# A change to a kernel

A Trainium2 kernel in raw Bass. Each change is traced through the code before it is run; then its result is given, and at the end why.

## The inputs

From the reference program:

~~~python
D_MODEL = 1024
BATCH = 1
SEQ = 256
DEPTH = 2
GRID_W = 64
MEM_LEN = 256
HEAD_DIM = 64
DA_HEADS = 4
DA_VDIM = 2 * HEAD_DIM
DA_QK = DA_HEADS * 2 * HEAD_DIM
DA_V = DA_HEADS * DA_VDIM
Q_BLOCK = 128
NA_HEADS = 8
NA_W = NA_HEADS * HEAD_DIM
NA_WIN_ROWS = 8
NA_WIN_COLS = 16
NA_QCOLS = 16
NA_KCOLS = 32
SC_W = 512
SC_K = 3
N_BRANCH = 3
BRANCH_W = 512
IN_SPLITS = (DA_QK, DA_QK, DA_V, NA_W, NA_W, NA_W, SC_W, SC_W, SC_W, N_BRANCH * D_MODEL)
IN_COLS = 7680
XA_HEADS = 4
XA_DIM = D_MODEL // XA_HEADS
D_FF = 2816
FFN_K = 3
ROPE_THETA = 10000.0
LN_EPS = 1e-5
D_MIX = D_MODEL
POOL_WIDTH = D_MIX // 4
POOL_WINDOWS = (2, 4, 8, 16)
POOL_GROUP = POOL_WIDTH // len(POOL_WINDOWS)
MOBA_WIDTH = D_MIX // 4
MOBA_HEADS = MOBA_WIDTH // HEAD_DIM
MOBA_BLOCK = 256
MOBA_TOPK = 3
MOBA_QCHUNK = 32
DIL_WIDTH = D_MIX // 4
DIL_HEADS = DIL_WIDTH // HEAD_DIM
DILATIONS = ((128, 1), (512, 4), (2048, 16))
CONV_WIDTH = D_MIX - POOL_WIDTH - MOBA_WIDTH - DIL_WIDTH
CONV_KERNEL = 31
def setup_inputs(seed=0):
    out = dict(first_inputs(seed))
    for name, value in second_inputs(seed + 1).items():
        if name != "x":
            out[name + "_2"] = value
    return out
def setup_inputs(seed=0):
    import zlib
    import numpy as np
    out = dict(_drawn_inputs(seed))
    spreads = {}
    factors = {'lam_q1': 6.622,
     'lam_q2': 4.96,
     'lam_k2': 7.276,
     'subln_g': 24.818,
     'rpb': 38.629,
     'ffn_conv_b': 8.0,
     'conv_b_2': 6.724,
     'conv_ln_b_2': 8.0}
    for name, (base, spread) in spreads.items():
        noise = np.random.default_rng([zlib.crc32(name.encode()), seed]).standard_normal(out[name].shape)
        drawn = base * np.exp(spread * noise) if base else spread * noise
        out[name] = __import__('jax').numpy.asarray(drawn.astype(out[name].dtype))
    for name, factor in factors.items():
        out[name] = (out[name] * factor).astype(out[name].dtype)
    return out
~~~

## The kernel

This version passes the check below. Parts that the changes do not touch are left out, as marked.

~~~python
import math
from contextlib import ExitStack
import numpy as np
import concourse.bass as bass
from concourse import mybir
P = 128
S = 256
D = 1024
KT = D // P
NB = KT // 2
DEPTH = 2
FF = 2816
# ... lines 13 to 20 left out
MIXER = ("cg", "ca", "qm", "km", "qd", "kd", "up", "vm", "vd")
TRI = P + S
MIXER_BANKS = {"cg": "acc0", "ca": "acc1", "qm": "acc2", "qm turned": "acc0", "km": "acc3", "km turned": "acc1",
               "qd": "acc2", "qd turned": "acc3", "kd": "acc0", "kd turned": "acc1", "up": "acc1", "vm": "acc2",
               "heads 0": "acc2", "heads 1": "acc1", "vd": "acc0", "heads 2": "out", "heads 3": "out"}
LNS = 3
# ... lines 27 to 54 left out
NC2 = 4 * 512 + 2 * TRI
class Signal:
    def __init__(self, sem, steps):
        self.sem = sem
        self.value = {k: n + 1 for n, k in enumerate(steps)}
    def at(self, key):
        return self.value[key]
class Bank:
    def __init__(self):
        self.reader = None
    def claim(self, pe, signal, key):
        if self.reader is not None:
            pe.wait_ge(self.reader[0].sem, self.reader[0].at(self.reader[1]))
        self.reader = (signal, key)
def plan():
    chunks, heads, steps = [], [], {}
    def add(kind, role, l, j=0, **more):
        chunks.append(dict(kind=kind, role=role, l=l, j=j, c=len(chunks), **more))
        return len(chunks) - 1
    def at(pos, *step):
# ... lines 75 to 80 stand in the diff
            todo.setdefault(pos, []).append(step)
# ... lines 82 to 92 stand in the diff
            at(add("F", "dk", l, j) + 2, "rot", chunks[-1])
            add("T", "va", l, j)
        for j in range(2):
            add("F", "qb", l, j)
            add("F", "kb", l, j)
            add("T", "vb", l, j)
        for j in range(2):
            add("F", "gc", l, j)
            c = add("F", "hc", l, j)
            add("F", "gb", l, j)
            at(c + 2, "short", (l, j))
            at(c + 4, "yc", (l, j))
        for half in range(2):
            for b in range(3):
                for j in range(2):
                    add("F", "gate", l, j, half=half, b=b)
            for b in range(3):
# ... lines 110 to 130 stand in the diff
                if j == 0:
                    chunks[c]["norm"] = norm
                add("F", "fg", l, j)
            for k in {FG - 2: (), FG - 1: (FG - 3, FG - 2)}.get(j, (j - 1,)) if j else ():
                add("O", "fo", l, k)
        norm += 1
        chunks[-1]["ends"] = norm
        for j in range(4):
            head("diff", j, base + 4 + 2 * j, True)
        for j in range(8):
            head("win", j, base + 12 + j, j % 2 == 1)
        for j in range(4):
# ... lines 143 to 149 stand in the diff
        for f in range(2):
            for j in range(FG + 1):
                if j < FG:
                    c = add("F", "sg", l, j, f=f)
                    if j == 0:
                        chunks[c]["norm"] = norm
                    add("F", "su", l, j, f=f)
# ... lines 157 to 159 left out
            chunks[-1]["ends"] = norm
            if l == DEPTH and f == 0:
                for n in range(3):
                    steps.setdefault(chunks[0]["part2"] + 3 + 2 * n, []).append(("trig", l, n))
# ... lines 164 to 166 left out
            for r, k in (("cg", "F"), ("ca", "F"), ("qm", "F"), ("km", "F"),
                         ("qd", "F"), ("kd", "F"), ("up", "T"), ("vm", "T"), ("vd", "T")):
# ... lines 169 to 173 left out
            chunks[-1]["ends"] = norm
    products = [c for c in chunks if c["kind"] != "M"]
    for n, c in enumerate(products):
        c["p"] = n
    return chunks, products, heads, steps, norm
def kernel_program(nc, xT, memT, consts, consts2, pos, par1, par2, bias, W, out):
    chunks, products, heads, steps, LAST = plan()
    END1 = 3 * DEPTH
    ctx = ExitStack()
    with ctx:
        def sb(name, shape, dt=F32, where=ctx):
            return where.enter_context(nc.sbuf_tensor(name, shape, dt))
        def sem(name):
            return ctx.enter_context(nc.semaphore(name))
        landing = ExitStack()
        raw = sb("raw", [P, RAW_RING, CH], where=landing)
        landing.close()
        wlo = sb("wlo", [P, RAW_RING, CH], F32R)
        whi = sb("whi", [P, HI_RING, CH], F32R)
        x = sb("x", [P, KT, S])
        _lead = sb("lead", [P, 48])
        xh = sb("xh", [P, KT, S], F32R)
        xl = sb("xl", [P, KT, S], F32R)
# ... lines 197 to 208 left out
        lnreg = ExitStack()
        sq = sb("sq", [P, 2, 512], where=lnreg)
        acc = sb("acc", [P, 512], where=lnreg)
        cen = sb("cen", [P, 2, 512], where=lnreg)
        lnreg.close()
        logit = sb("logit", [P, 2, 2, S])
        ew = sb("ew", [P, 4, S])
# ... lines 216 to 255 stand in the diff
        _skip4 = sb("skip_mem", [P, 24 * 256], where=oxs)
# ... lines 257 to 263 stand in the diff
        fth = sb("fth", [P, 512], where=ff)
        fp = sb("fp", [P, 512], where=ff)
# ... lines 266 to 282 stand in the diff
        yc2 = sb("yc2", [P, 2, S], where=ff)
        _lead_z = sb("lead_z", [P, 96], where=ff)
        zh = sb("zh", [P, KT, S], F32R, ff)
        zl = sb("zl", [P, KT, S], F32R, ff)
        ff.close()
# ... lines 288 to 298 left out
        poolm = cc[:, 0:2048].rearrange("p (t g s) -> p t g s", t=2, g=4)
        biasc = cc[:, 2048:2048 + 2 * TRI].rearrange("p (b s) -> p b s", b=2)
# ... lines 301 to 304 left out
        for c in chunks:
# ... lines 306 to 313 left out
            elif c["kind"] in ("F", "T"):
# ... lines 315 to 322 left out
            for name, what, *_ in steps.get(c["c"], []):
# ... lines 324 to 326 left out
                if name == "mix" and c["kind"] in ("F", "T"):
                    mix_bank[what["n"]] = (f"acc{turn % 4}", accM[:, turn % 4, :])
                    turn += 1
                elif name == "mix":
# ... lines 331 to 334 left out
        for c in chunks:
            for name, what, *more in steps.get(c["c"], []):
                key = what["n"] if isinstance(what, dict) and "n" in what else what["c"] if isinstance(what, dict) \
                    else what
                stage.setdefault(name, []).append(key)
# ... lines 340 to 344 left out
        def await_split(engine, c):
            engine.wait_ge(split_lo.sem, split_lo.at(c))
        used = sig("used", [c["c"] for c in products if "ends" not in c])
        ACT_TAKES = ("dq", "dk", "va", "qb", "kb", "vb", "gb", "gc", "gate", "xk", "xv", "xq", "fu", "fg")
# ... lines 349 to 351 left out
        def finished(c):
            return (obank, (c["ends"], NB - 1)) if "ends" in c else (used, c["c"])
        def await_chunk(engine, c):
            signal, key = finished(c)
            engine.wait_ge(signal.sem, signal.at(key))
# ... lines 357 to 363 left out
        def gain(n, k):
            if n == END1 + 1:
                return c0[:, C0["first_g"][0] + k:C0["first_g"][0] + k + 1]
            return col("norm_g", ((n - END1 - 1) % 3) * KT + k, 1, P2)
        def taker(c):
            if c["role"] in MIXER:
# ... lines 370 to 375 stand in the diff
        obank = sig("obank", [(n, b) for n in ended for b in range(NB)])
        resid = sig("resid", [(n, b) for n in ended for b in range(NB)])
        squared = sig("squared", [(n, b) for n in norms for b in range(NB)])
# ... lines 379 to 405 left out
        for c in chunks:
            for name, what, *_ in steps.get(c["c"], []):
                if (name == "scores" and what["kind"] == "diff") or (name == "mix" and what["kind"] != "diff"):
# ... lines 409 to 417 left out
        mixed = sig("mixed", stage["mix"])
        oscaled = sig("oscaled", stage["mix"])
        o2 = sig("o2", [n for n in stage["mix"] if hs[n]["kind"] == "diff"])
        omean = sig("omean", [n for n in stage["mix"] if hs[n]["kind"] == "diff"])
        oroot = sig("oroot", [n for n in stage["mix"] if hs[n]["kind"] == "diff"])
        backed = sig("backed", stage["back"])
        back_hi = sig("back_hi", stage["back"])
        back_lo = sig("back_lo", stage["back"])
# ... lines 426 to 445 left out
        mix_moved = sig("mix_moved", [(l, r) for l in L2 for r in ("up", "vm", "vd")])
# ... lines 447 to 481 left out
        by_role = {}
        for c in chunks:
            by_role.setdefault((c["role"], c["l"]), []).append(c)
        part2_from = by_role["sg", DEPTH][0]["c"]
# ... lines 486 to 506 left out
        def lead(pos):
            return pos + LEAD - 1 if pos < len(chunks) and "ends" in chunks[pos] else pos + LEAD
        def layer_of(c):
            return c["l"] % DEPTH
        def unpack(t, c):
            v = t[:, hi_slot(c) if t is whi else raw_slot(c), :]
# ... lines 513 to 516 left out
            return v.rearrange("p (k n) -> p k n", k=KT)
# ... lines 518 to 534 left out
        def _(sp):
# ... lines 536 to 539 left out
            for c in chunks:
                r = raw_slot(c)
                if c["c"] >= RAW_RING:
                    old = chunks[c["c"] - RAW_RING]
                    if old["kind"] == "M":
                        await_split(sp, old["c"])
                    else:
                        await_chunk(sp, old)
                src = memT if c["kind"] == "M" else W[c["p"]]
                sp.dma_start(raw[:, r, :], src).then_inc(landed[r], 16)
                for n in wins:
                    if c["c"] == by_role["dq", hs[n]["l"]][0]["c"] + 12 + hs[n]["j"]:
# ... lines 552 to 560 left out
        def _(pool):
# ... lines 562 to 571 left out
            def norm(n):
# ... lines 573 to 580 left out
                if n == LNS:
                    pool.wait_ge(xnew.sem, xnew.at((n, NB - 1)))
                    pool.dma_start(par[:, 0:NP1], par1[1]).then_inc(par_in, 16)
                if n == END1 - 1:
                    last = by_role["xo", DEPTH - 1][-1]
                    await_chunk(pool, last)
                    pool.dma_start(cc[:, :], consts2).then_inc(cc_in, 16)
# ... lines 588 to 595 left out
            for c in chunks:
                for name, what, *more in steps.get(c["c"], []):
                    if name == "mix" and what["kind"] == "diff":
                        pool.wait_ge(omean.sem, omean.at(what["n"]))
                        nc.gpsimd.tensor_tensor(ort, oms, mhalf, ALU.pow).then_inc(oroot.sem, 1)
                    if name == "short":
                        pool.wait_ge(short_summed.sem, short_summed.at(what))
                        pool.wait_ge(act_took.sem, act_took.at(by_role["gb", what[0]][what[1]]["c"]))
                        nc.gpsimd.tensor_tensor(cv[:, :, :], cv[:, :, :], gbv[:, :, :], ALU.mult)\
# ... lines 605 to 608 left out
                if "ends" in c:
                    norm(c["ends"])
                    if c["ends"] == END1:
                        norm(END1 + 1)
        @block.scalar
        def _(act):
            BEFORE_SPLIT = ("scores", "rot", "back", "mix", "yc", "lam")
            def split(c):
                n = c["c"]
                act.wait_ge(landed[raw_slot(c)], 16 * (n // RAW_RING + 1))
                if c["kind"] == "M":
                    act.wait_ge(used.sem, used.at(c["after"]))
# ... lines 621 to 627 left out
            def split_at(pos):
                while splits[0] <= min(pos, len(chunks) - 1):
                    splits[0] += 1
                    split(chunks[splits[0] - 1])
# ... lines 632 to 643 left out
            def norm(n, between=None, late=None):
# ... lines 645 to 649 left out
                        if b >= 1:
                            square(n, b - 1)
                    square(n, NB - 1)
                else:
# ... lines 654 to 660 stand in the diff
                if n == 0:
                    act.wait_ge(c0_in, 16)
                elif n == LAST:
                    pass
                else:
                    act.wait_ge(par_in, 16 * (1 + (n > LNS)))
                if late:
                    late()
                for b in range(NB):
                    act.wait_ge(centred.sem, centred.at((n, b)))
                    for m in range(2):
# ... lines 672 to 676 left out
                        else:
                            if n == 0:
                                g, bb = (c0[:, C0[q][0] + k:C0[q][0] + k + 1] for q in ("emb_g", "emb_b"))
                            else:
                                g, bb = (col(q, ((n - 1) % 3) * KT + k) for q in ("ln_g", "ln_b"))
                            ins = nc.scalar.activation(x[:, k, :], src, ACT.Identity, bias=bb, scale=g)
                    ins.then_inc(xnew.sem, 1)
                    if n in fed:
                        act.wait_ge(xnew.sem, xnew.at((n, b)))
                        nc.scalar.activation(xh[:, 2 * b:2 * b + 2, :], x[:, 2 * b:2 * b + 2, :], ACT.Copy)\
                            .then_inc(xhi.sem, 1)
# ... lines 688 to 694 stand in the diff
                nc.scalar.activation(dst, bank_ap, ACT.Copy).then_inc(act_took.sem, 1)
            def take(c, pos):
                r, j, l = c["role"], c["j"], c["l"]
                if "ends" in c:
                    if c["role"] == "sd" and c["f"] == 0:
# ... lines 700 to 706 stand in the diff
                src = banks_of[c["c"]] if c["kind"] not in ("O", "M") else None
                pair = src.rearrange("p (m s) -> p m s", m=2) if c["kind"] in ("F", "T") else None
                if r in ("dq", "dk"):
                    if j == 1:
                        act.wait_ge(roped.sem, roped.at(by_role[r, l][0]["c"]))
                    copy_out(rraw[:, (r == "dk") * 1, :], c, src)
                elif r in ("va", "vb"):
                    copy_out((va if r == "va" else vb)[:, :, j * S:(j + 1) * S], c, pair)
                elif r in ("qb", "kb"):
                    copy_out((qb if r == "qb" else kb)[:, 2 * j:2 * j + 2, :], c, pair)
                elif r in ("gb", "gc"):
                    if j == 1 and r == "gb":
                        act.wait_ge(yc_sum.sem, yc_sum.at((l, 0)))
                    if j == 1 and r == "gc":
                        act.wait_ge(dve_took.sem, dve_took.at(by_role["hc", l][0]["c"]))
                    copy_out((gbv if r == "gb" else gcv)[:, :, :], c, pair)
                elif r == "gate":
                    if c["half"] == 1:
                        old = [b for b in by_role["branch", l] if b["half"] == 0 and b["b"] == c["b"]][0]
                        act.wait_ge(dve_took.sem, dve_took.at(old["c"]))
                    act.wait_ge(used.sem, used.at(c["c"]))
                    nc.scalar.activation(gates[:, c["b"], 2 * j:2 * j + 2, :], pair, ACT.Tanh, scale=0.5)\
                        .then_inc(act_took.sem, 1)
                elif r == "branch" and c["b"] == 2:
                    key = (layer_of(c), c["half"])
                    act.wait_ge(merged.sem, merged.at(key))
                    nc.scalar.activation(mh[:, 4 * c["half"]:4 * c["half"] + 4, :], macc[:, :, :], ACT.Copy,
                                         scale=0.5).then_inc(merged_hi.sem, 1)
                elif r == "xk":
                    copy_out(kx[:, 2 * j:2 * j + 2, :], c, pair)
                elif r == "xv":
                    copy_out(vx[:, :, j * S:(j + 1) * S], c, pair)
                elif r == "xq":
# ... lines 740 to 742 left out
                elif r == "fg":
                    copy_out(fgp[:, j % 2, :, 1:S + 1], c, pair)
                    split_at(lead(pos))
# ... lines 746 to 749 left out
                elif r == "sg":
                    if j == 0:
                        split_at(lead(pos) - 1)
                    act.wait_ge(dve_took.sem, dve_took.at(c["c"]))
                    nc.scalar.activation(fth[:, :], fa[:, :], ACT.Tanh, scale=0.5).then_inc(f_tanh.sem, 1)
                elif r == "su":
                    if j:
                        split_at(lead(pos))
                        hidden(c)
                    else:
                        hidden(c)
                        split_at(lead(pos))
                    return True
                return False
            def hidden(c):
                j = c["j"]
                if (j >= 2):
                    down = by_role["fo" if c["role"] == "fg" else "sd", c["l"]]
# ... lines 768 to 772 left out
            def step(name, what, part=0):
                if name == "yc":
                    j = what[1]
                    act.wait_ge(yc_sum.sem, yc_sum.at(what))
                    nc.scalar.activation(yh[:, 2, 2 * j:2 * j + 2, :], cv[:, :, :], ACT.Copy)\
# ... lines 778 to 781 left out
                elif name == "scores":
                    n, kind = what["n"], what["kind"]
                    scale = 0.125 if kind == "diff" else 1.0 if kind != "xa" else 0.0625
# ... lines 785 to 787 left out
                    for i in range(4 if kind == "diff" else 2):
                        if kind == "diff":
                            src = scoreP[:, i // 2, (i % 2) * S:(i % 2 + 1) * S]
                        elif kind == "xa":
# ... lines 792 to 802 left out
                elif name == "mix" and what["kind"] == "diff":
# ... lines 804 to 810 left out
                elif name == "back":
                    n, kind, j = what["n"], what["kind"], what["j"]
                    act.wait_ge(backed.sem, backed.at(n))
                    if kind == "xa":
# ... lines 815 to 821 left out
                elif name == "trig" and part == 2:
                    act.wait_ge(angled, 1)
                    nc.scalar.activation(cs2[:, :, :], angle[:, :, :], ACT.Sin).then_inc(tabled, 1)
            def move_tokens(c):
# ... lines 826 to 829 left out
                for t in range(2):
                    dst = up[:, t, :] if r == "up" else v2[:, t, (r == "vd") * S:(r == "vd") * S + S]
# ... lines 832 to 851 left out
            def keep_pool(l):
                act.wait_ge(pool_done.sem, pool_done.at(l))
                nc.scalar.activation(pooled[:, :, :].rearrange("p a b -> p (a b)"), outP[:, :], ACT.Copy)\
# ... lines 855 to 880 left out
            def mixer(l):
# ... lines 882 to 887 left out
                split_next(m["up"])
# ... lines 889 to 895 left out
                move_tokens(m["up"])
# ... lines 897 to 924 left out
            norm(0, late=lambda: split_at(0))
            split_at(LEAD - 1)
            for c in chunks:
# ... lines 928 to 934 left out
                for name, what, *more in steps.get(pos, []):
                    if name not in BEFORE_SPLIT and not split_done:
                        split_at(lead(pos))
                        split_done = True
                    step(name, what, *more)
                if not split_done:
                    split_at(lead(pos))
            take(chunks[-1], len(chunks))
        @block.tensor
        def _(pe):
# ... lines 945 to 951 left out
            def norm_stats(n):
                outB.claim(pe, varied, n)
                if n <= END1:
                    turnB.claim(pe, ysums, n)
                    for k in range(KT):
                        if k % 2 == 0:
                            await_x(pe, n, k // 2)
                        ins = mm(turnP[:, 0:S], ones[:, :], x[:, k, :], k == 0, k == KT - 1)
                    ins.then_inc(ystats.sem, 1)
                for signal, key, src in ((summed, (n, NB - 2), accq), (squared, (n, NB - 1), sq[:, (NB - 1) % 2, :])):
                    pe.wait_ge(signal.sem, signal.at(key))
                    for h in range(2):
                        ins = mm(outP[:, 0:S], ones[:, :], src[:, h * S:(h + 1) * S], signal is summed and h == 0,
                                 signal is squared and h == 1)
# ... lines 966 to 978 left out
            def product(c, hooks, k0=0, k1=KT):
                r, kind = c["role"], c["kind"]
                if kind == "M":
                    return
                if k0 == 0:
                    await_split(pe, c["c"])
                hi, lo = unpack(whi, c), unpack(wlo, c)
                a_hi, a_lo = (mh, ml) if r == "mo" else (oh, ol) if r == "xo" else (zh, zl) if r == "wo" \
                    else (memh, meml) if r in ("xk", "xv") else (xh, xl)
# ... lines 988 to 995 stand in the diff
                    dst = banks_of[c["c"]]
                    for k in range(k0, k1):
                        for fn in hooks.get(k, []):
                            fn()
                        if c.get("norm") is not None and k % 2 == 0:
                            xlo = xlo2 if c["norm"] > END1 else xlo1 if k else xlo0
                            pe.wait_ge(xlo.sem, xlo.at((c["norm"], k // 2)))
                        for m in range(2):
                            first, last = k == 0 and m == 0, k == KT - 1
                            o = dst[:, m * S:(m + 1) * S]
                            if kind == "F":
# ... lines 1007 to 1015 left out
                    if k1 == KT:
# ... lines 1017 to 1038 left out
                else:
                    n = next(d["ends"] for d in chunks[c["c"]:] if "ends" in d)
                    group = [d for d in by_role[r, c["l"]] if d.get("f") == c.get("f")]
# ... lines 1042 to 1044 left out
                    elif r == "mo":
                        pe.wait_ge(merged_lo.sem, merged_lo.at((c["l"], j // 2)))
                    elif r == "xo":
                        h = [h["n"] for h in heads if h["kind"] == "xa" and h["l"] == c["l"] and h["j"] == j][0]
                        pe.wait_ge(back_lo.sem, back_lo.at(h))
                    elif r == "fo":
                        pe.wait_ge(f_lo.sem, f_lo.at(by_role["fg", c["l"]][j]["c"]))
                    elif r == "sd":
                        g = [d for d in by_role["su", c["l"]] if d["f"] == c["f"] and d["j"] == j][0]
# ... lines 1054 to 1060 left out
                    first, last = c is group[0], c is group[-1]
# ... lines 1062 to 1076 left out
                    if not last and k1 == KT:
                        ins.then_inc(used.sem, 1)
            def step(name, what):
# ... lines 1080 to 1085 left out
                elif name == "scores":
                    n, kind, j = what["n"], what["kind"], what["j"]
                    if kind == "diff":
                        for i in range(2):
                            scoreB[i].claim(pe, expd, n)
                        pe.wait_ge(roped.sem, roped.at(by_role["dk", what["l"]][j // 2]["c"]))
                        for i in range(4):
                            mp, t = i // 2, i % 2
                            rows = slice(64 * mp, 64 * mp + 64)
                            ins = mm(scoreP[:, mp, t * S:(t + 1) * S], qr[rows, j, t * P:(t + 1) * P],
                                     kr[rows, j, :], True)
                    elif kind == "xa":
                        scoreB[j % 2].claim(pe, expd, n)
                        for r in ("xq", "xk"):
                            c = [c for c in by_role[r, what["l"]] if c["j"] == j][0]
                            pe.wait_ge(act_took.sem, act_took.at(c["c"]))
                        for t in range(2):
                            for k in range(2):
                                ins = mm(scoreP[:, j % 2, t * S:(t + 1) * S], qx[:, j % 2, k, t * P:(t + 1) * P],
                                         kx[:, 2 * j + k, :], k == 0, k == 1)
                    else:
# ... lines 1107 to 1109 left out
                        pe.wait_ge(act_took.sem, act_took.at(by_role["kb", what["l"]][j // 4]["c"]))
# ... lines 1111 to 1127 left out
                elif name == "mix":
# ... lines 1129 to 1131 left out
                    w = {"diff": P, "xa": S}.get(kind, 64)
                    v, c = {"diff": (va, by_role.get(("va", l))), "win": (vb, by_role.get(("vb", l))),
                            "xa": (vx, by_role.get(("xv", l)))}[kind]
                    v0 = w * j
                    c = c[{"diff": j // 2, "win": j // 4, "xa": 0}[kind]]
                    if kind == "xa":
                        c = [d for d in by_role["xv", l] if d["j"] == j][0]
# ... lines 1139 to 1144 left out
                elif name == "back":
# ... lines 1146 to 1148 left out
                    for d in range(2 if kind == "xa" else 1):
# ... lines 1150 to 1159 left out
            def scores(l, i):
# ... lines 1161 to 1165 left out
                for t in range(2):
                    ins = mm(scoreP[:, i % 2, tri(t)], q2[rows, (kind == "d") * 1, j // 2, t * P:(t + 1) * P],
                             k2[rows, (kind == "d") * 1, j // 2, keys(t)], True)
# ... lines 1169 to 1177 left out
            def weigh(l, i):
# ... lines 1179 to 1186 left out
                mm(o[:, 0:S], v2[:, 0, v0:v0 + 64], e[:, 0:S], True, False)
                mm(o[:, P:S], v2[:, 1, v0:v0 + 64], e[:, S:TRI], False, True).then_inc(mix_weighed.sem, 1)
            def pool(l):
                outB.claim(pe, pool_kept, l)
                pe.wait_ge(mix_moved.sem, mix_moved.at((l, "up")))
                pe.wait_ge(cc_in, 16)
                for g in range(4):
                    for t in range(2):
                        ins = mm(outP[64 * (g % 2):64 * (g % 2) + 64, (g // 2) * S:(g // 2 + 1) * S],
                                 up[:, t, 64 * g:64 * g + 64], poolm[:, t, g, :], t == 0, t == 1)
                ins.then_inc(pool_done.sem, 1)
            def pool_weights(l):
# ... lines 1199 to 1201 left out
                for g in range(4):
                    rows = slice(64 * (g % 2), 64 * (g % 2) + 64)
                    ins = mm(outP[rows, (g // 2) * S:(g // 2 + 1) * S], pw[rows, g // 2, :],
                             pooled[rows, g // 2, :], True)
# ... lines 1206 to 1221 left out
            def mixer(l):
# ... lines 1223 to 1246 left out
                product(m["up"], {}, 0, 1)
                scores(l, 3)
                product(m["up"], {}, 1, 8)
# ... lines 1250 to 1291 left out
            PE_STEPS = ("rot", "back", "mix", "turn", "scores")
            SPREAD = 8
            pe.wait_ge(set_up, 2)
            def needs(c, name, what):
                return c["role"] == "xo" and name == "back" and what["j"] == c["j"]
# ... lines 1297 to 1302 left out
            for c in chunks:
                pos = c["c"]
                if c["role"] in MIXER + ("wo",):
                    if c["role"] == "cg":
                        mixer(c["l"])
                    if "ends" in c:
                        hook(pos + 1, 7, lambda n=c["ends"]: norm_stats(n))
                        hook(pos + 2, 4, lambda n=c["ends"]: norm_spread(n))
                    continue
                mine = [s for s in steps.get(pos, []) if s[0] in PE_STEPS]
                needed = [i + 1 for i, (name, what, *_) in enumerate(mine) if c["kind"] == "M" or needs(c, name, what)]
# ... lines 1314 to 1317 left out
                    else:
                        hook(pos, SPREAD * (i - first) // (len(mine) - first),
                             lambda name=name, what=what: step(name, what))
                product(c, hooks.get(pos, {}))
# ... lines 1322 to 1328 stand in the diff
                    norm_stats(n)
                    norm_spread(n)
                    if n == END1:
                        hook(pos + 1, 7, lambda n=n + 1: norm_stats(n))
# ... lines 1333 to 1337 left out
        def _(dve):
# ... lines 1339 to 1345 left out
            BEFORE_SPLIT = ("scores", "rot", "back", "mix", "turn", "yc", "lam")
            def split(c):
                n = c["c"]
                dve.wait_ge(split_hi.sem, split_hi.at(n))
                if c["kind"] == "M":
# ... lines 1351 to 1357 left out
            def split_at(pos):
                while splits[0] <= min(pos, len(chunks) - 1):
                    splits[0] += 1
                    split(chunks[splits[0] - 1])
# ... lines 1362 to 1400 left out
            def norm_var(n):
                rms = n > END1
                if n == 0:
                    dve.wait_ge(c0_in, 16)
                if not rms:
# ... lines 1406 to 1408 left out
                tiny_stats(1.0 / D, not rms, sums, msq, var, LN_EPS if not rms else RMS_EPS, varied.sem)
            def norm_diag(n):
                rms = n > END1
                dve.wait_ge(rooted.sem, rooted.at(n))
                diagonals(1.0 / D, sums, root, mroot, diaged.sem, None if rms else mdiaged.sem)
# ... lines 1414 to 1420 stand in the diff
                if between and rms:
                    between()
                if rms and n != LAST:
# ... lines 1424 to 1431 left out
                def scale(b):
                    if b >= 2:
                        dve.wait_ge(xnew.sem, xnew.at((n, b - 2)))
                    v.tensor_tensor(c3(b), bank_of_x(b), ra, ALU.mult).then_inc((centred if rms else scaled).sem, 1)
# ... lines 1436 to 1442 left out
                for b in range(NB):
                    if b >= 2:
                        scale(b)
                    if rms:
# ... lines 1447 to 1450 left out
                    if n in fed and b == 2:
                        dve.wait_ge(xhi.sem, xhi.at((n, 0)))
                        v.tensor_tensor(xl[:, 0:2, :], x[:, 0:2, :], xh[:, 0:2, :].bitcast(F32), ALU.subtract)\
# ... lines 1454 to 1460 stand in the diff
                link(v.tensor_tensor(own, rows.rearrange("p (g s) -> p g s", s=P),
                                     ident.unsqueeze(1).broadcast_to([P, 2, P]), ALU.mult))
                return v.tensor_reduce(dst, own, AX, ALU.add)
# ... lines 1464 to 1471 left out
            def diagonals(inv, sums, root_, mroot_, done, mdone):
# ... lines 1473 to 1475 left out
                if mdone is None:
# ... lines 1477 to 1481 left out
            def take(c, pos):
                r, j, l = c["role"], c["j"], c["l"]
                if "ends" in c:
                    if c["role"] == "sd" and c["f"] == 0:
# ... lines 1486 to 1492 stand in the diff
                src = banks_of[c["c"]] if c["kind"] not in ("O", "M") else None
                pair = src.rearrange("p (m s) -> p m s", m=2) if c["kind"] in ("F", "T") else None
                if r in DVE_TAKES:
                    dve.wait_ge(used.sem, used.at(c["c"]))
                if r == "hc":
                    if j == 0:
                        for e in (0, S + 1):
                            link(v.memset(pc[:, :, e:e + 1], 0.0))
                    dve.wait_ge(act_took.sem, act_took.at(by_role["gc", l][j]["c"]))
                    v.tensor_tensor(pc[:, :, 1:S + 1], gcv[:, :, :], pair, ALU.mult).then_inc(dve_took.sem, 1)
                elif r == "branch":
                    half, b = c["half"], c["b"]
                    dst = macc if b == 0 else mtmp
                    if b == 0:
                        last = [g for g in by_role["gate", l] if g["half"] == half][-1]
# ... lines 1508 to 1510 left out
                    v.scalar_tensor_tensor(dst[:, :, :].rearrange("p a b -> p (a b)"),
                                           gates[:, b, :, :].rearrange("p a b -> p (a b)"), 1.0, src,
                                           ALU.add, ALU.mult).then_inc(dve_took.sem, 1)
                    if b:
                        dve.wait_ge(dve_took.sem, dve_took.at(c["c"]))
                        ins = v.tensor_tensor(macc[:, :, :], macc[:, :, :], mtmp[:, :, :], ALU.add)
# ... lines 1517 to 1524 left out
                elif r == "fg":
# ... lines 1526 to 1537 left out
                    split_at(lead(pos))
# ... lines 1539 to 1543 left out
                elif r == "sg":
                    if c.get("norm") is not None:
# ... lines 1546 to 1550 left out
                    split_at(lead(pos) - (j == 0))
# ... lines 1552 to 1554 left out
                elif r == "su":
# ... lines 1556 to 1560 left out
                    if j:
                        split_at(lead(pos))
                        hidden_lo(c)
                    else:
                        hidden_lo(c)
                        split_at(lead(pos))
# ... lines 1567 to 1572 left out
            def scale_tables():
                dve.wait_ge(tabled, 1)
                link(v.tensor_tensor(csr[:, :, :], cs2[:, :, :], rstdb[:, :].unsqueeze(1).broadcast_to([P, 2, S]),
                                     ALU.mult))
            def turned_to(c):
                if c["role"] in ("dq", "dk"):
                    return (kr if c["role"] == "dk" else qr)[:, 2 * c["j"]:2 * c["j"] + 2, :]
                return (k2 if c["role"][0] == "k" else q2)[:, (c["role"][1] == "d") * 1, :, :]
# ... lines 1581 to 1609 left out
            def root_scaled(c):
                r = c["role"]
                dve.wait_ge(used.sem, used.at(c["c"]))
                cos, sin = (csr[:, i, :].unsqueeze(1).broadcast_to([P, 2, S]) for i in range(2))
# ... lines 1614 to 1677 left out
            def mixer(l):
# ... lines 1679 to 1692 left out
                split_next(m["up"])
# ... lines 1694 to 1779 left out
            def step(name, what, part=0):
                if name == "short":
                    j = what[1]
                    hc = by_role["hc", what[0]][j]["c"]
                    dve.wait_ge(dve_took.sem, dve_took.at(hc))
                    for i in range(3):
                        for m in range(2):
                            w = col("sc_w", 4 * i + 2 * j + m)
                            src = pc[:, m, i:i + S]
                            if i == 0:
                                ins = v.tensor_scalar(cv[:, m, :], src, w, None, ALU.mult)
                            else:
                                ins = v.scalar_tensor_tensor(cv[:, m, :], src, w, cv[:, m, :], ALU.mult, ALU.add)
# ... lines 1793 to 1795 left out
                elif name == "yc":
                    j = what[1]
                    dve.wait_ge(yc_hi.sem, yc_hi.at(what))
                    v.tensor_tensor(yl[:, 2, 2 * j:2 * j + 2, :], cv[:, :, :],
# ... lines 1800 to 1856 left out
                elif name == "mix":
# ... lines 1858 to 1863 left out
                    else:
                        dve.wait_ge(mixed.sem, mixed.at(n))
                        w, at = (S, 0) if kind == "xa" else (64, 64 * (j % 2))
# ... lines 1867 to 1941 left out
    at = {"dq": 0, "dk": 512, "va": 1024, "qb": 1536, "kb": 2048, "vb": 2560, "gb": 3072, "gc": 3584, "hc": 4096}
# ... lines 1943 to 1970 left out
def layout(i):
    _, products, _, _, _ = plan()
    out = {}
    for name, key in (("xT", "x"), ("memT", "mem")):
# ... lines 1975 to 1997 left out
    back = t[:, None] - t[None, :]
# ... lines 1999 to 2045 left out
~~~

## The check

Each version is built for the chip and then run in the instruction-level simulator with its race detector on. The run must end, and the outputs must be finite and agree with the reference within bounds. A version can fail by a data race, a semaphore race, a deadlock, NaN or inf, wrong values, a read of memory that it has not written, or a refusal by the build. The simulator fills memory that was never written with NaN and refuses most reads of bytes that still belong to an earlier tile.

## Change 1, to the kernel above

~~~diff
--- before.py
+++ after.py
@@ -75,6 +75,9 @@
         steps.setdefault(pos, []).append(step)
     norm = 0
     for l in range(DEPTH):
+        if l:
+            for r, j in (("xk", 1), ("xv", 1)):
+                add("T" if r == "xv" else "F", r, l, j, mem=mem)
         base = len(chunks)
         todo = {}
         def at(pos, *step):
@@ -82,11 +85,12 @@
         def head(kind, j, pos, last):
             h = dict(kind=kind, l=l, j=j, n=len(heads))
             heads.append(h)
+            close = kind == "xa" and l == 1
             at(pos, "scores", h)
             at(pos + 1, "turn", h)
-            at(pos + 2, "mix", h)
+            at(pos + 2 - close, "mix", h)
             if last:
-                at(pos + 3, "back", h)
+                at(pos + 3 - close, "back", h)
         at(base + 1, "lam", l)
         for j in range(2):
             at(add("F", "dq", l, j) + 2, "rot", chunks[-1])
@@ -110,21 +114,26 @@
                 add("B", "branch", l, 0, half=half, b=b)
         for j in range(3):
             add("O", "mo", l, j)
-        add("M", "mem", l)
+        mem = add("M", "mem", l)
         chunks[-1]["after"] = [c["c"] for c in chunks if c["role"] == "branch"][-1]
         add("O", "mo", l, 3)
         chunks[base]["norm"] = norm
         norm += 1
         chunks[-1]["ends"] = norm
         where = {}
-        for r, j in (("xk", 0), ("xv", 0), ("xk", 1), ("xv", 1), ("xq", 0), ("xk", 2), ("xq", 1), ("xk", 3),
-                     ("xq", 2), ("xq", 3), ("xv", 2), ("xv", 3)):
-            where[r, j] = add("T" if r == "xv" else "F", r, l, j)
+        order = (("xk", 0), ("xv", 0), ("xk", 1), ("xv", 1), ("xq", 0), ("xk", 2), ("xq", 1), ("xk", 3),
+                 ("xq", 2), ("xq", 3), ("xv", 2), ("xv", 3)) if l == 0 else \
+            (("xk", 2), ("xv", 2), ("xk", 3), ("xq", 0), ("xq", 1), ("xq", 2), ("xq", 3), ("xv", 3))
+        for r, j in order:
+            where[r, j] = add("T" if r == "xv" else "F", r, l, j, mem=mem)
         chunks[where["xq", 0]]["norm"] = norm
         for j in range(4):
             add("O", "xo", l, j)
         norm += 1
         chunks[-1]["ends"] = norm
+        if l == 0:
+            for r, j in (("xk", 0), ("xv", 0)):
+                add("T" if r == "xv" else "F", r, 1, j, mem=mem)
         for j in range(FG + 1):
             if j < FG:
                 c = add("F", "fu", l, j)
@@ -143,7 +152,8 @@
             head("xa", j, where["xq", j] + 2, True)
         order = dict(lam=-1, scores=0, rot=1, back=2, mix=3, turn=4, short=5, yc=6)
         for pos, some in todo.items():
-            steps[pos] = sorted(some, key=lambda s: order[s[0]])
+            behind = [s for s in some if s[0] == "mix" and s[1]["kind"] == "xa" and l == 1]
+            steps[pos] = sorted([s for s in some if s not in behind], key=lambda s: order[s[0]]) + behind
     norm += 1
     chunks[0]["part2"] = len(chunks)
     for l in range(DEPTH, 2 * DEPTH):
@@ -216,40 +226,42 @@
         wd = sb("wd", [P, 2, S])
         eT = sb("eT", [P, 2, 2, S])
         otok = sb("otok", [P, 2, S])
+        kvs = ExitStack()
+        kx = sb("kx", [P, KT, S], where=kvs)
+        vx = sb("vx", [P, 2, D], where=kvs)
         part1 = ExitStack()
         yh = sb("yh", [P, 3, 4, S], F32R, part1)
         yl = sb("yl", [P, 3, 4, S], F32R, part1)
         att = ExitStack()
         biasr = sb("biasr", [P, 3, 2, S], where=att)
-        qr = sb("qr", [P, 4, S], where=att)
-        kr = sb("kr", [P, 4, S], where=att)
         qb = sb("qb", [P, 4, S], where=att)
         kb = sb("kb", [P, 4, S], where=att)
-        va = sb("va", [P, 2, 512], where=att)
         vb = sb("vb", [P, 2, 512], where=att)
+        gbv = sb("gbv", [P, 2, S], where=att)
+        rotary = ExitStack()
+        qr = sb("qr", [P, 4, S], where=rotary)
+        kr = sb("kr", [P, 4, S], where=rotary)
+        va = sb("va", [P, 2, 512], where=rotary)
+        rotary.close()
+        gates = sb("gates", [P, 3, 4, S], where=att)
+        sct = ExitStack()
+        mtmp = sb("mtmp", [P, 4, S], where=sct)
+        sct.close()
+        gcv = sb("gcv", [P, 2, S], where=att)
+        pc = sb("pc", [P, 2, S + 2], where=att)
+        cv = sb("cv", [P, 2, S], where=att)
         att.close()
         mrg = ExitStack()
         mh = sb("mh", [P, KT, S], F32R, mrg)
         ml = sb("ml", [P, KT, S], F32R, mrg)
         macc = sb("macc", [P, 4, S], where=mrg)
         mrg.close()
-        hold = ExitStack()
-        _skip = sb("skip_att", [P, 30 * 256], where=hold)
-        gates = sb("gates", [P, 3, 4, S], where=hold)
-        gbv = sb("gbv", [P, 2, S], where=hold)
-        gcv = sb("gcv", [P, 2, S], where=hold)
-        pc = sb("pc", [P, 2, S + 2], where=hold)
-        cv = sb("cv", [P, 2, S], where=hold)
-        mtmp = sb("mtmp", [P, 4, S], where=hold)
-        hold.close()
         part1.close()
         xat = ExitStack()
         memh = sb("memh", [P, KT, S], F32R, xat)
         meml = sb("meml", [P, KT, S], F32R, xat)
         _skip2 = sb("skip_y", [P, 8 * 256], where=xat)
         _skip3 = sb("skip_m", [P, 20 * 256], where=xat)
-        kx = sb("kx", [P, KT, S], where=xat)
-        vx = sb("vx", [P, 2, D], where=xat)
         qx = sb("qx", [P, 2, 2, S], where=xat)
         xat.close()
         oxs = ExitStack()
@@ -257,7 +269,18 @@
         oh = sb("oh", [P, KT, S], F32R, oxs)
         ol = sb("ol", [P, KT, S], F32R, oxs)
         oxs.close()
+        kvs.close()
         ff = ExitStack()
+        cc = sb("cc", [P, NC2], where=ff)
+        cs2 = sb("cs2", [P, 2, S], where=ff)
+        angle = sb("angle", [P, 2, S], where=ff)
+        csr = angle
+        _trail_c = sb("trail_c", [P, 256], where=ff)
+        q2 = sb("q2", [P, 2, 2, S], where=ff)
+        k2 = sb("k2", [P, 2, 2, S], where=ff)
+        v2 = sb("v2", [P, 2, 512], where=ff)
+        up = sb("up", [P, 2, S], where=ff)
+        pooled = sb("pooled", [P, 2, S], where=ff)
         fu = sb("fu", [P, 2, 512], where=ff)
         fgp = sb("fgp", [P, 2, 2, S + 2], where=ff)
         fa = sb("fa", [P, 512], where=ff)
@@ -266,17 +289,8 @@
         _lead_f = sb("lead_f", [P, 120], where=ff)
         fh = sb("fh", [P, 2, 2, S], F32R, ff)
         fl = sb("fl", [P, 2, 2, S], F32R, ff)
-        cc = sb("cc", [P, NC2], where=ff)
-        cs2 = sb("cs2", [P, 2, S], where=ff)
-        angle = sb("angle", [P, 2, S], where=ff)
-        csr = angle
         posf = sb("posf", [P, S], where=ff)
         posi = sb("posi", [P, S], mybir.dt.int32, ff)
-        q2 = sb("q2", [P, 2, 2, S], where=ff)
-        k2 = sb("k2", [P, 2, 2, S], where=ff)
-        v2 = sb("v2", [P, 2, 512], where=ff)
-        up = sb("up", [P, 2, S], where=ff)
-        pooled = sb("pooled", [P, 2, S], where=ff)
         hpad = sb("hpad", [P, 2, S + TAPS - 1], where=ff)
         sgm = sb("sgm", [P, 512], where=ff)
         yc = sb("yc", [P, 2, S], where=ff)
@@ -370,6 +384,8 @@
                 return (mix_moved if c["kind"] == "T" else mix_took), (c["l"], c["role"])
             return (act_took if c["role"] in ACT_TAKES else dve_took), c["c"]
         norms = list(range(LAST + 1))
+        covered = [c["ends"] for c in chunks if "ends" in c and c is not chunks[-1]
+                   and chunks[c["c"] + 1]["role"] == "xk"]
         ended = [n for n in norms if n not in (0, END1 + 1)]
         lns = [n for n in norms if n <= END1]
         fed = [n for n in norms if n not in (END1, LAST)]
@@ -654,7 +670,7 @@
                     for b in range(NB):
                         await_x(act, n, b)
                         square(n, b)
-                if between and (n > END1 or n % LNS == 1):
+                if between and (n > END1 or n in covered):
                     between()
                 if END1 < n < LAST:
                     return
@@ -688,7 +704,7 @@
                     elif n == END1:
                         act.wait_ge(xnew.sem, xnew.at((n, b)))
                         upper(n + 1, b)
-                if between and n <= END1 and n % LNS != 1:
+                if between and n <= END1 and n not in covered:
                     between()
             def copy_out(dst, c, bank_ap):
                 act.wait_ge(used.sem, used.at(c["c"]))
@@ -700,7 +716,7 @@
                         norm(c["ends"])
                         return True
                     norm(c["ends"], lambda: split_at(pos + 2),
-                         (lambda: split_at(pos + 3)) if c["role"] == "mo" else None)
+                         (lambda: split_at(pos + 3)) if c["ends"] in covered else None)
                     if c["ends"] == END1:
                         norm(END1 + 1)
                     return True
@@ -988,8 +1004,7 @@
                 if r in ("fo", "sd"):
                     a_hi, a_lo = fh[:, c["j"] % 2, :, :], fl[:, c["j"] % 2, :, :]
                 if r in ("xk", "xv"):
-                    mem = by_role["mem", c["l"]][0]["c"]
-                    await_split(pe, mem)
+                    await_split(pe, c["mem"])
                 if kind in ("F", "T"):
                     for name in claims[c["c"]] if k0 == 0 else []:
                         bank[name].claim(pe, *taker(c))
@@ -1322,7 +1337,7 @@
                 n = c.get("ends")
                 if n is None or c["role"] == "sd" and c["f"] == 0:
                     continue
-                if c["role"] == "mo":
+                if n in covered:
                     hook(pos + 1, 5, lambda n=n: norm_stats(n))
                     hook(pos + 2, 1, lambda n=n: norm_spread(n))
                 elif n <= END1 or n == LAST:
@@ -1414,7 +1429,7 @@
             def norm(n, between=None, late=None):
                 rms = n > END1
                 norm_front(n)
-                if between and not rms and n % LNS == 1:
+                if between and not rms and n in covered:
                     between()
                 norm_var(n)
                 norm_diag(n)
@@ -1454,7 +1469,7 @@
                             .then_inc(xlo0.sem, 1)
                 if n == END1:
                     lo_part(n + 1, NB - 1)
-                if between and n <= END1 and n % LNS != 1:
+                if between and n <= END1 and n not in covered:
                     between()
             def own_tokens(rows, dst, q):
                 own = diag[:, :, q, :]
@@ -1486,7 +1501,7 @@
                         norm_front(c["ends"])
                         return True
                     norm(c["ends"], lambda: split_at(pos + 2),
-                         (lambda: split_at(pos + 3)) if c["role"] == "mo" else None)
+                         (lambda: split_at(pos + 3)) if c["ends"] in covered else None)
                     if c["ends"] == END1:
                         norm(END1 + 1)
                     return True
~~~

### Trace

1. The diff, in order.
- plan: layer 1's xk/xv 0 move behind layer 0's xo, and xk/xv 1 move ahead of layer 1's dq.
- head: `close` brings xa mix and back one position earlier for l=1.
- mem and order: `mem=mem` is stored per product; layer 1 gets a list of eight.
- steps: xa mixes of layer 1 are placed last (`behind`).
- SBUF: kx, vx get their own stack; att, gates, mtmp and the ff order change.
- `covered` replaces `n % LNS` and `role == "mo"` on ACT, DVE and PE.
- PE awaits `c["mem"]`.

2. The plan by hand. Ends: mo 1, xo 2, fo 3 for layer 0; mo 4, xo 5, fo 6 for layer 1. The chunk after ends 1, 2, 3, 4 is an xk, so covered = {1, 2, 3, 4}; 5 and END1 = 6 stay out. `base = len(chunks)` follows the two early products, so `chunks[base]["norm"]` still lands on dq. by_role["xk", 1] is in order j = 0..3, and lookups match on j.

3. Which memory copy do the early products read? `mem` is layer 0's M chunk for xk/xv 0 and 1 of layer 1, and layer 1's own for the rest. `src = memT` serves both, so the data are equal. PE executes `await_split(pe, c["mem"])`, so the split precedes.

4. Addresses, in units of 256 words from kx.
- kx 0-8, vx 8-16, yh 16-28, yl 28-40.
- biasr 40-46, qb 46-50, kb 50-54, vb 54-58, gbv 58-60.
- qr 60-64, kr 64-68, va 68-72, with gates over 60-72.
- mtmp 72-76, with gcv 72-74, pc 74-76.02, cv after it.
- mh 40-48, ml 48-56, macc 56-60.
- memh 16-24, meml 24-32, qx 60-64, oh 40-48, ol 48-56.
- ff: cc 0-11, cs2 and angle 11-15, pad to 16, q2 to pooled 16-32, fu 32-36, fgp 36-40.03, fa, fth, fp to 46.03, fh 46.5-50.5, fl to 54.5.

5. Do kx, vx, memh survive the FFN of layer 0? Active FFN buffers start at 32. cc at 0-11 is loaded in the pool's `n == END1 - 1`, i.e. norm 5, after `await_chunk(pool, last)` with last the xo of layer 1; scores and mixes reading kx, vx come before that on PE. The Trainium skill states that matmuls start and complete in program order. The bytes hold.

6. Does layer 1's xk 0 overwrite layer 0's kx too early? copy_out waits `used.at(c["c"])`, a later PE increment than layer 0's xa scores and mixes. Closed by that wait.

7. yh of layer 1 over memh. First writers are the diff and window `back` (ACT waits `backed`) and yc (ACT waits yc_sum). Both chains start from PE work later than xk 1 and xv 1. The M split of layer 1 waits used of the last branch, so yh, yl are read by then.

8. gates over qr, kr, va. Diff scores end at base+10 and mixes at base+12; the first gate is at base+18 and ACT waits `used.at(c["c"])`. In layer 1, qr and va overwrite layer 0's gates long after DVE's branch work, since dq waits on norm data. Closed.

9. macc over vb and gbv. The last window mix is at base+19+2 = base+21, and the first branch at base+24. Does DVE wait for that branch's used? `if r in DVE_TAKES` does so; the tuple is left out, though the branch reads its PSUM source there. gbv is read by Pool in short(1) at base+18. DVE's yc(1) at base+20 waits yc_hi, which ACT raises after yc_sum; the Pool line's increment is left out, but ACT's copy of cv needs that product. Ordered before macc.

10. mtmp over gcv and pc. gcv is read by DVE in hc, pc by DVE in short. mtmp comes at base+25. The yc_hi wait lies between. pc's edge columns are zeroed at `if j == 0` of every layer, so mtmp's remains do not leak.

11. mh and ml over biasr, qb, kb, vb. Window scores end at base+19, mixes at base+21; mh waits `merged`, behind branch products. oh, ol over mh, ml: ACT waits `backed`, later on PE than mo. FFN buffers over oh, ol follow xo through norm 2, whose data fu needs.

12. biasr now lies over fa, fth, fp, which is new. SP issues at dq+12+j for layer 1, after chunk dq+12+j-RAW_RING has finished. Unless the ring were above 14 chunks, that is at or past xk 1, behind every fo; fo waits f_lo, the end of the use of fa. The SP lines at 552-560 are left out. A ring chunk is an 8 by 256 fp32 block per partition, 8 KiB, and the Trainium skill gives about 208 KiB usable, so more than 14 beside whi, x, xh, xl and 81 KiB here cannot be.

13. Norms 2 and 3 with two products beside them. PE: xk runs to k=5, then norm_stats; xv to k=1, then norm_spread; then fu 0 or dq 0 waits xlo. Does a split need a product that waits on the norm? `between` splits up to c+3 after the front, `late` up to c+4 before centring. The same distances hold after mo, where c+1, c+2 carry the same hooks; chunk c+3, the only one needing x, would block a split of c+4 only with a one-slot ring. Stats need squares and sums, made before `between`. No cycle appears.

14. Layer 1's xa heads. Positions: xk2 0, xv2 1, xk3 2, xq0-3 at 3-6, xv3 7, xo 8-11. Scores at 5, 6, 7, 8; turn and mix at 6, 7, 8, 9; back at 7, 8, 9, 10. Does mix precede its turn? The order dict gives mix 3, turn 4, but `+ behind` puts mix last on every engine. xo j at 8+j needs back j at 7+j. Mix 3 at 9 needs xv3 of 7. The qx ring of two: xq2 at 5 is taken after scores 0, which run inside product 5; xq3 after scores 1 at 6. otok: back(h-1) precedes mix(h) in each list.

15. Could turn and mix at one position deadlock? DVE lists turn and mix in BEFORE_SPLIT, so its work on them is not held by a split. The bodies are partly left out; no visible wait points back.

16. Space: ff is 20764 words against 20508, growth 1 KiB; the total cannot be formed. fh's offset moves by 8192 words, so its alignment is unchanged.

17. The riskiest new accesses are the biasr DMA over FFN buffers, closed by SP's ring wait in `await_chunk(sp, old)`, and macc over vb, closed by the branch's place on PE. Every overlap traced has an ordering and the schedule has no visible cycle. The forecast is a pass, with the left-out bank plan and the 1 KiB as remaining doubt.

Verdict before the run: it passes the check (chance of passing: 80 in 100).

### Result

The version passed the check.

## Why change 1 passed

A near version deadlocked:

~~~text
DeadlockException: Deadlock detected!
simulate(): machine quiescent with 25 timeline(s) still parked — deadlock:
  core 0 I-11172: parked on SemWait { wait: SyncWait { sync_type: semaphore, id: 159, ant_name: Some("back_lo"), wait_mode: sem_ge_imm, wait_value: Some(21), wait_reg: None }, receive_overhead_ns: 12 }
  core 0 I-1994: parked on SemWait { wait: SyncWait { sync_type: semaphore, id: 146, ant_name: Some("maxed"), wait_mode: sem_ge_imm, wait_value: Some(31), wait_reg: None }, receive_overhead_ns: 8 }
[cut]
~~~

From that version to this one:

~~~diff
--- before.py
+++ after.py
@@ -86,9 +86,10 @@
             h = dict(kind=kind, l=l, j=j, n=len(heads))
             heads.append(h)
+            close = kind == "xa" and l == 1
             at(pos, "scores", h)
             at(pos + 1, "turn", h)
-            at(pos + 2, "mix", h)
+            at(pos + 2 - close, "mix", h)
             if last:
-                at(pos + 3, "back", h)
+                at(pos + 3 - close, "back", h)
         at(base + 1, "lam", l)
         for j in range(2):
@@ -123,5 +124,5 @@
         order = (("xk", 0), ("xv", 0), ("xk", 1), ("xv", 1), ("xq", 0), ("xk", 2), ("xq", 1), ("xk", 3),
                  ("xq", 2), ("xq", 3), ("xv", 2), ("xv", 3)) if l == 0 else \
-            (("xk", 2), ("xv", 2), ("xk", 3), ("xv", 3), ("xq", 0), ("xq", 1), ("xq", 2), ("xq", 3))
+            (("xk", 2), ("xv", 2), ("xk", 3), ("xq", 0), ("xq", 1), ("xq", 2), ("xq", 3), ("xv", 3))
         for r, j in order:
             where[r, j] = add("T" if r == "xv" else "F", r, l, j, mem=mem)
@@ -152,5 +153,6 @@
         order = dict(lam=-1, scores=0, rot=1, back=2, mix=3, turn=4, short=5, yc=6)
         for pos, some in todo.items():
-            steps[pos] = sorted(some, key=lambda s: order[s[0]])
+            behind = [s for s in some if s[0] == "mix" and s[1]["kind"] == "xa" and l == 1]
+            steps[pos] = sorted([s for s in some if s not in behind], key=lambda s: order[s[0]]) + behind
     norm += 1
     chunks[0]["part2"] = len(chunks)
~~~

The easiest place to break is layer 1's cross-attention tail. PE's "xo" product waits `back_lo.at(h)`, so head j's "back" must come on PE no later than xo j.

The near version listed xk2, xv2, xk3, xv3, xq0 to xq3, so xq j stood at 4+j and xo j at 8+j. `at(where["xq", j] + 2)` put scores at 6+j, mix at 8+j and back at 9+j: one position after the product that waits for it.

The message fits. "back" has 12 steps per layer (4 diff, 4 win, 4 xa), so `back_lo` 21 is layer 1's xa head 0. I-11172 is likely PE in xo 0. Counted over 16 heads per layer, `maxed` 31 is likely xa head 2, whose scores sit at position 8 beside the blocked xo 0.

In the passing version xv3 moves behind the queries, so xq j is at 3+j, and `at(pos + 3 - close, "back", h)` gives 7+j, before 8+j. Mix now shares turn's position, and `+ behind` keeps it after turn despite `mix=3, turn=4`. Layer 0 keeps the old spacing, with backs at 9, 11, 13, 14 and xo at 12 to 15. The rule comes from the code; the message confirms it.

The trace in hindsight. The forecast was right. Step 14 decided it: it placed back j at 7+j before xo j at 8+j, which is where the near version failed, and read `+ behind` as keeping mix after turn. 

Step 17 ranked the biasr DMA and macc as riskiest; the near run points to step 14's spot.

Step 12 inferred the 8 KiB ring block, since CH is not printed. Step 13's ring argument rested on an unprinted HI_RING, and steps 9 and 15 on left-out lines. The pass settles, for the simulator, the doubts on the 1 KiB of space and the bank plan; a chip was not run.

To carry over. When products are taken out of a software-pipelined list, recount for each head the position of the step that feeds a later product on the same in-order queue against that product's own position, and recheck the order of steps that now share a position.
